# A change to a kernel

A Trainium2 kernel in raw Bass. Each change is traced through the code before it is run; then its result is given, and at the end why.

## The inputs

From the reference program:

~~~python
D_MODEL = 2048
BATCH = 1
SEQ = 256
DEPTH = 1
CTX_LEN = 256
GRID_W = 64
MIX_WIDTH = D_MODEL
MLSTM_HEAD_DIM = 128
MLSTM_HEADS = (MIX_WIDTH // 2) // MLSTM_HEAD_DIM
MLSTM_WIDTH = MLSTM_HEADS * MLSTM_HEAD_DIM
MLSTM_CHUNK = 128
DIFF_V_DIM = 128
DIFF_QK_DIM = DIFF_V_DIM // 2
DIFF_HEADS = (MIX_WIDTH - MLSTM_WIDTH) // DIFF_V_DIM
DIFF_WIDTH = DIFF_HEADS * DIFF_V_DIM
ROPE_FREQS = DIFF_QK_DIM // 4
ROPE_BASE = 10000.0
Q_BLOCK = 128
D_FF = 5632
CONV_W = 3
N_MOD = 6
EPS = 1e-6
OFF_MQ = 0
OFF_MK = MLSTM_WIDTH
OFF_MV = 2 * MLSTM_WIDTH
OFF_MO = 3 * MLSTM_WIDTH
OFF_MG = 4 * MLSTM_WIDTH
OFF_DQ = OFF_MG + 4 * MLSTM_HEADS
OFF_DK = OFF_DQ + DIFF_HEADS * 2 * DIFF_QK_DIM
OFF_DV = OFF_DK + DIFF_HEADS * 2 * DIFF_QK_DIM
IN_COLS = OFF_DV + DIFF_WIDTH
DEPTH_2 = 2
ROPE_THETA = 10000.0
GQA_HEADS = 8
GQA_KV_HEADS = 2
GQA_GROUP = GQA_HEADS // GQA_KV_HEADS
GQA_HEAD_DIM = 128
GQA_WIDTH = GQA_HEADS * GQA_HEAD_DIM
MLA_HEADS = 8
MLA_NOPE_DIM = 128
MLA_ROPE_DIM = 64
def setup_inputs(seed=0):
    out = dict(first_inputs(seed))
    for name, value in second_inputs(seed + 1).items():
        if name != "x":
            out[name + "_2"] = value
    return out
def setup_inputs(seed=0):
    import zlib
    import numpy as np
    out = dict(_drawn_inputs(seed))
    spreads = {}
    factors = {'g_pre_mix': 4.003,
     'g_post_mix': 3.4,
     'conv_qk_b': 8.0,
     'g_mlstm': 6.493,
     'lambda_q1': 8.0,
     'lambda_k1': 2.952,
     'lambda_q2': 2.944,
     'g_diff': 4.935,
     'g_pre_ffn': 2.818,
     'g_post_ffn': 3.78,
     'conv_ffn_b': 7.447,
     'ctx_2': 4.299,
     'b_ada_2': 8.0,
     'norm_g_2': 8.0,
     'q_gain_2': 8.0,
     'k_gain_2': 8.0,
     'cq_gain_2': 8.0,
     'ckv_gain_2': 8.0,
     'w_uq_2': 3.735,
     'final_g_2': 2.911}
    for name, (base, spread) in spreads.items():
        noise = np.random.default_rng([zlib.crc32(name.encode()), seed]).standard_normal(out[name].shape)
        drawn = base * np.exp(spread * noise) if base else spread * noise
        out[name] = __import__('jax').numpy.asarray(drawn.astype(out[name].dtype))
    for name, factor in factors.items():
        out[name] = (out[name] * factor).astype(out[name].dtype)
    return out
~~~

## The kernel

This version passes the check below. Parts that the changes do not touch are left out, as marked.

~~~python
import math
from contextlib import ExitStack
import numpy as np
import concourse.bass as bass
from concourse import mybir
F32 = mybir.dt.float32
F32R = mybir.dt.float32r
I32 = mybir.dt.int32
ACT = mybir.ActivationFunctionType
ALU = mybir.AluOpType
AX_X = mybir.AxisListType.X
P = 128
D = 2048
KT = D // P
LAT_TILES = (0, 1)
ALL_TILES = (0, 1, 2, 3)
CTX_TILES = (2, 3)
TOK = 4 * P
HEADS = 8
HD = 128
# ... lines 21 to 29 left out
SPLIT_SLOTS = 4
# ... lines 31 to 77 left out
    def __init__(self, kind, w, ktiles, col, width, tiles, lhs, act, dve, pe=None, pool=None, store=None):
        self.kind, self.w, self.ktiles, self.col, self.width = kind, w, ktiles, col, width
        self.tiles, self.lhs = tiles, lhs
# ... lines 81 to 97 left out
        self.order = list(range(self.n_units))
# ... lines 99 to 112 left out
        self.steps = steps
        self.hooks = hooks
# ... lines 115 to 118 left out
        self.early = 0
        self.ready = None
# ... lines 121 to 148 left out
def build(nc, A):
    ctx = ExitStack()
    with ctx:
# ... lines 152 to 236 left out
        lat_lo = sem("lat_lo")
# ... lines 238 to 276 left out
        a_out = sem("a_out")
# ... lines 278 to 290 left out
        order = {"act": act_order, "dve": dve_order, "pool": pool_order}
        def chain(eng, who, ins):
            counts[who] += 1
            ins.then_inc(order[who], 1)
            eng.wait_ge(order[who], counts[who])
        x_spill = nc.dram_tensor("x_spill", [2 * P, D], F32, kind="Internal").ap()
        xc_spill = nc.dram_tensor("xc_spill", [2 * P, D], F32, kind="Internal").ap()
        gate_rows = nc.dram_tensor("gate_rows", [5, D], F32, kind="Internal").ap()
# ... lines 299 to 307 stand in the diff
        acc_turned = [0, 0]
        def number_units(steps):
            for g, j in steps:
                g.slots.append(counted["slot"])
                landings[counted["slot"] % RAW_SLOTS] += 16 if g.pick is None else 16 * UNIT_K
# ... lines 313 to 334 left out
        def gemms(mains, sums=(), lead=8, tail=3, rest=4, side=None, first=None, then=None, start=(), hooks=None, hosts=None, prev=(), fill=0, ready=None, late=None, needs=None):
# ... lines 336 to 350 left out
            steps, place_of = list(start), []
# ... lines 352 to 356 left out
            for i, m in enumerate(sums):
# ... lines 358 to 363 left out
                n = mains.index(alone[at][0]) if at < len(alone) else len(mains) - 1
# ... lines 365 to 371 left out
                first_at = steps.index((m, 0))
# ... lines 373 to 384 left out
            phase.ready = ready
            if fill:
                program[-1][2].fill_next = (phase, fill)
            program.append(("gemms", None, phase))
# ... lines 389 to 408 left out
        def head_norms(dve, parts, stats, scratch, after=None):
# ... lines 410 to 412 left out
            for x, _ in parts:
# ... lines 414 to 416 left out
                yield
                chain(dve, "dve", dve.reduce_sum(ms[:, at_:at_ + n], sq, AX_X))
                chain(dve, "dve", dve.tensor_scalar(ms[:, at_:at_ + n], ms[:, at_:at_ + n], 1.0 / d, None, ALU.mult))
                yield
# ... lines 421 to 424 left out
            yield
            at_ = 0
            for x, gain in parts:
                for h in range(x.shape[1]):
# ... lines 429 to 434 left out
                    if h % 4 == 3:
                        yield
                at_ += x.shape[1]
            chain(dve, "dve", last)
            yield
        def rope_parts(x, n, half, cos, sin, s1, s2):
# ... lines 441 to 452 left out
            def join(dve):
# ... lines 454 to 490 left out
        V_GMIX, V_GFFN, V_NORM = 64, 80, (96, 112)
# ... lines 492 to 533 left out
        stage(early={"act": s0_act_loads}, pool=s0_pool, pe=s0_pe, act=s0_act, dve=s0_dve)
        neg_lam = lam[:, 5:6]
        tc = {"pe": 5, "act": 3, "dve": 6, "pool": 0}
        def step(who, n=1):
# ... lines 538 to 540 left out
        def mod_groups(w, b, pair, vecs):
            out = []
            for q in range(D // 512):
                for blk, vec in vecs:
# ... lines 545 to 564 left out
                    def dve(e, g, i=i, vec=vec, q=q):
                        e.wait_ge(mod_out, i + 1)
                        turned = banks[g.bank + 1][:, :].rearrange("p (k r) -> p k r", r=P)
# ... lines 568 to 578 left out
        def sum_groups(w, b, pair, blk, vec=None, both=0, row=None, gain=None):
            out = []
            for half in range(D // FMA_W):
# ... lines 582 to 588 left out
                turned = max(acc_used[a] for a in mine)
# ... lines 590 to 594 left out
                def pool(e, mine=mine, turned=turned, zeroed=zeroed, col=col, row0=row0, half=half):
                    if turned:
                        e.wait_ge(sum_out, turned)
# ... lines 598 to 658 left out
                def dve(e, g, mine=mine, half=half, row0=row0):
# ... lines 660 to 672 left out
                    ready = row0 if gain is None else row0 + 2
                    if ready:
                        e.wait_ge(rows_stored, 16 * ready)
# ... lines 676 to 700 left out
        fill = {}
        n_seen = {"k": KT, "sq": 1, "res": 0}
        def join_hooks(steps, parts):
            hooks = {"pe": {}, "act": {}, "dve": {}, "pool": {}}
            for who, at, what in parts(lambda g, j: steps.index((g, j))):
                hooks[who].setdefault(at, []).append(what)
            return hooks
        def norm_join(group0, X, nt, z, tmp, hi, lo, gain, v_shift, v_scale, pre, late, spin):
            kb = n_seen["k"]
            n_seen["k"] += KT
# ... lines 711 to 713 left out
            zb = n_seen["z"] = n_seen.get("z", -KT // 2) + KT // 2
            def scale_dve(q):
                def dve(e):
                    if q >= 2:
                        e.wait_ge(norm_tr, kb + 2 * q - 2)
                    for t in range(nt):
                        last = e.tensor_scalar(z[:, q % 2, t, :], X[:, t, 2 * P * q:2 * P * q + 2 * P], tiny[:, 56 + t:57 + t], None, ALU.mult)
# ... lines 721 to 732 left out
            def spin_pe(e):
                before = group0.banks_from
                e.wait_ge(evac_act, before.number + 1)
                e.wait_ge(evac_dve, before.number + 1)
                for _ in range(spin):
                    e.matmul(banks[group0.bank + 3][:, :], ident, cst[:, 0:512], start=True, stop=True)
# ... lines 739 to 748 left out
            scales = n_seen["scale"] = n_seen.get("scale", 0) + 1
# ... lines 750 to 761 left out
            def cast_pool(q):
                def pool(e):
                    k = 2 * q + 1
                    e.wait_ge(norm_aff, kb + k + 1)
                    e.tensor_copy(hi[:, k, 0:w], tmp[:, k % 4, 0:w]).then_inc(norm_hi, 1)
                return pool
            def split_dve(q):
                def dve(e):
                    for k in (2 * q, 2 * q + 1):
                        if k % 2:
                            e.wait_ge(norm_hi, (kb + k + 1) // 2)
                        else:
                            e.wait_ge(norm_aff, kb + k + 1)
                            chain(e, "dve", e.tensor_copy(hi[:, k, 0:w], tmp[:, k % 4, 0:w]))
                        e.tensor_tensor(lo[:, k, 0:w], tmp[:, k % 4, 0:w], hi[:, k, 0:w].bitcast(F32),
                                        ALU.subtract).then_inc(norm_split, 1)
                return dve
            def hooks(steps):
                def parts(at):
                    yield "act", 0, pre["act"]
                    yield "dve", 0, first_dve
                    yield "pool", 0, pre["pool"]
                    yield "pe", 0, spin_pe
                    for q in range(KT // 2):
                        yield "pe", at(group0, max(q - 1, 0)), turn_pe(q)
                        later = 0 if q < 2 else at(group0, 7) + 1 if q == 7 else at(group0, q + 1)
                        yield "act", later, affine_act(q)
                        yield "pool", later, cast_pool(q)
                        yield "dve", later, split_dve(q)
                        if q + 2 < KT // 2:
                            yield "dve", later, scale_dve(q + 2)
                return join_hooks(steps, parts)
            def ready(e, k):
                e.wait_ge(norm_split, kb + k + 1)
            return hooks, ready
        def turn_piece(X, tiles, k, hi, lo, scale):
            n = n_seen["lat"] = n_seen.get("lat", 0) + 1
            w = P * len(tiles)
            def pe(e, bank):
                e.wait_ge(lat_lo, n - 1)
                for t in range(len(tiles)):
                    mm = e.transpose(bank[:, P * t:P * t + P], X[:, t, P * k:P * k + P], ident)
                mm.then_inc(lat_tr, 1)
            def act(e, bank):
                e.wait_ge(lat_tr, n)
                e.activation(hi[:, k, 0:w], bank[:, 0:w], ACT.Copy, scale=vecT[:, scale + k:scale + k + 1]).then_inc(lat_hi, 1)
            def dve(e, bank):
                e.wait_ge(lat_hi, n)
                e.scalar_tensor_tensor(lo[:, k, 0:w], bank[:, 0:w], vecT[:, scale + k:scale + k + 1],
                                       hi[:, k, 0:w].bitcast(F32), ALU.mult, ALU.subtract).then_inc(lat_lo, 1)
            return pe, act, dve
        def rows_piece(X, hi, lo):
            n = n_seen["lat"] = n_seen.get("lat", 0) + 1
            def pe(e, bank):
                e.wait_ge(lat_lo, n - 1)
                for t in range(4):
                    mm = e.transpose(bank[:, P * t:P * t + P], X[:, t, :], ident)
                mm.then_inc(lat_tr, 1)
            def act(e, bank):
                e.wait_ge(lat_tr, n)
                e.activation(hi[:, :], bank[:, :], ACT.Copy).then_inc(lat_hi, 1)
            def dve(e, bank):
# ... lines 824 to 830 stand in the diff
            b0 = 4 - 4 * (counted["main"] % 2)
            w = P * nt
            def turn_pe(q):
# ... lines 834 to 839 stand in the diff
                            e.wait_ge(cat_lo_done, base + i - 3)
                        for t in range(nt):
                            mm = e.transpose(banks[b0 + i % 4][:, P * t:P * t + P], X[:, t, P * k:P * k + P], ident)
                        mm.then_inc(cat_tr, 1)
                return pe
            def hi_act(q):
                def act(e):
                    for i in (2 * q, 2 * q + 1):
                        e.wait_ge(cat_tr, base + i + 1)
                        e.activation(hi[:, 2 * order[q] + i % 2, 0:w], banks[b0 + i % 4][:, 0:w], ACT.Copy).then_inc(cat_hi_done, 1)
                return act
            def lo_dve(q):
                def dve(e):
                    for i in (2 * q, 2 * q + 1):
                        k = 2 * order[q] + i % 2
                        e.wait_ge(cat_hi_done, base + i + 1)
                        e.tensor_tensor(lo[:, k, 0:w], banks[b0 + i % 4][:, 0:w], hi[:, k, 0:w].bitcast(F32),
                                        ALU.subtract).then_inc(cat_lo_done, 1)
                return dve
            def hooks(steps):
                def parts(at):
                    for q in range(KT // 2):
                        yield "pe", at(group0, max(q - 2, 0)), turn_pe(q)
                        later = at(group0, 7) + 1 if q == 7 else at(group0, q + 1)
                        yield "act", later, hi_act(q)
                        yield "dve", later, lo_dve(q)
                    if more is not None:
                        yield from more(at)
                return join_hooks(steps, parts)
            def ready(e, k):
                e.wait_ge(cat_lo_done, base + k + 1)
            def turned(e):
                e.wait_ge(cat_tr, base + KT)
            return hooks, ready, turned
        def act_copies(dst, func=ACT.Copy):
            def act(e, g):
                for j, t in enumerate(g.tiles):
# ... lines 877 to 880 left out
        def dve_copies(dst):
            def dve(e, g):
                for j, t in enumerate(g.tiles):
# ... lines 884 to 887 left out
        def proj(w, ktiles, col, width, tiles, lhs, dst):
            return Group("A", w, ktiles, col, width, tiles, lhs, act_copies(dst), dve_copies(dst))
        def proj_act(w, ktiles, col, width, tiles, lhs, dst):
            def act(e, g):
                for j, t in enumerate(g.tiles):
# ... lines 893 to 896 left out
            return Group("A", w, ktiles, col, width, tiles, lhs, act, dve)
        a_items, a_heads, a_kheads = [0], [0], [0]
        def attention(nheads, qtiles, key_tiles, comps, scale, q_of, k_of, v_of, out_of, bufs, group=1, pool=None, extra={}, ahead=0, probs_free=None):
# ... lines 900 to 902 left out
            N = len(items)
            ib, hb, kb = a_items[0], a_heads[0], a_kheads[0]
            a_items[0] += N
# ... lines 906 to 913 left out
            if C == 2:
                q_bank, k_bank, scores_banks, turned, products = banks[7], banks[1], ((2, 3), (4, 5)), (0, 0), (6, 6)
            else:
                q_bank, k_bank, scores_banks, turned, products = banks[0], banks[1], ((2,), (3,)), (4, 5), (6, 7)
# ... lines 918 to 932 left out
            def pe_scores(e, i):
                h, n = items[i]
                gi = ib + i
# ... lines 936 to 945 left out
            def pe_turn(e, i):
                gi = ib + i
# ... lines 948 to 950 left out
                for j in range(nk):
                    mm = e.transpose(banks[turned[i % 2]][:, P * j:P * j + P], Pb[:, i % 2, 0, P * j:P * j + P], ident)
                mm.then_inc(a_tr, 1)
            def pe_pv(e, i):
                h, n = items[i]
                gi = ib + i
                e.wait_ge(a_trcopy, gi + 1)
                if i >= lag:
                    e.wait_ge(a_out, gi - lag + 1)
# ... lines 960 to 963 left out
            def pe(e):
                for s in range(-3, N + 1):
                    if s in extra:
                        e.wait_ge(a_kcopy, kidx(items[min(s + 2, N - 1)][0]) + 1)
                        extra[s][0](e, k_bank)
                    if 0 <= s + 3 < N and items[s + 3][1] == 0:
                        pe_prep(e, items[s + 3][0])
                    if 0 <= s + 2 < N:
                        pe_scores(e, s + 2)
                    if 0 <= s < N:
# ... lines 974 to 976 left out
            def act_kcopy(e, h):
                e.wait_ge(a_prep, hb + h + 1)
                if h >= 2 * group:
                    e.wait_ge(a_scores, ib + (h - group) * nq)
# ... lines 981 to 995 left out
            def act_trcopy(e, i):
# ... lines 997 to 1000 left out
                e.activation(PT[:, i % 2, 0:keys], banks[turned[i % 2]][:, 0:keys], ACT.Copy).then_inc(a_trcopy, 1)
# ... lines 1002 to 1014 left out
            def dve_qcopy(e, h):
                e.wait_ge(a_prep, hb + h + 1)
                if h >= 2:
                    e.wait_ge(a_scores, ib + (h - 1) * nq)
                last = e.tensor_scalar(qT[:, h % 2, 0:nq * P], q_bank[:, 0:nq * P], scale, None, ALU.mult)
                last.then_inc(a_qcopy, 1)
            def dve_max(e, i):
                e.wait_ge(a_scores, ib + i + 1)
                if i >= 4:
                    e.wait_ge(a_out, ib + i - 3)
# ... lines 1025 to 1027 left out
            def dve_probs(e, i):
                e.wait_ge(a_exp, ib + i + 1)
# ... lines 1030 to 1036 left out
            def dve_out(e, i):
                h, n = items[i]
                e.wait_ge(a_pv, ib + i + 1)
                e.wait_ge(a_probs, ib + i + 1)
                o = out_of(h, qtiles[n])
                e.tensor_scalar(o, banks[products[i % 2]][:, 0:P], stat(i, 0, 2), None, ALU.mult).then_inc(a_out, 1)
            def dve(e):
                for s in range(-3, N + 1):
                    if 0 <= s + 3 < N and items[s + 3][1] == 0:
# ... lines 1046 to 1048 left out
                    if 0 <= s + 2 < N:
                        dve_max(e, s + 2)
                    if 0 <= s + 1 < N:
                        dve_probs(e, s + 1)
                    if 0 <= s - 1 < N:
                        dve_out(e, s - 1)
                    for n in range(ahead):
                        if s == N - 2 * (ahead - n) + 1:
                            fill["dve"](e, n)
            stage(fill=ahead, pe=pe, act=act, dve=dve, pool=pool or (lambda e: None))
        a_splits = [0]
        def queries_nope_rope(q_bank, nq, qn, qr_of, q_hi, q_lo, qr, k_hi, k_lo, kr_hi, kr_lo):
            ib, hb, sb = a_items[0], a_heads[0], a_splits[0]
            w = nq * P
            n_qr = n_seen["a_qr"] = n_seen.get("a_qr", 0) + 1
# ... lines 1064 to 1069 left out
            def act(e, h):
                if h >= 2:
                    e.wait_ge(a_scores, ib + (h - 1) * nq)
# ... lines 1073 to 1100 left out
        def queries_grouped(q_bank, k_bank, nq, q_of, k_of, scale, q_hi, q_lo, k_hi, k_lo, k_free):
            ib, hb, sb = a_items[0], a_heads[0], a_splits[0]
            khb = n_seen.setdefault("khi", 0)
            a_kheads[0] += HEADS // 4
            n_seen["khi"] += HEADS // 4
            w = nq * P
            def pe(e, h):
                if h % 4 == 0:
                    if h > 0:
                        e.wait_ge(lat_lo, k_free)
# ... lines 1111 to 1117 left out
            def act(e, h):
# ... lines 1119 to 1121 left out
                if h >= 2:
                    e.wait_ge(a_scores, ib + (h - 1) * nq)
# ... lines 1124 to 1136 left out
        def layer_attention(entry, qtiles, keys_of, queries, v_of, out_of, bufs, gates, gate_col, gates_out, extra={}, ahead=0, probs_free=None):
            prep_pe, prep_act, prep_dve, scores, _ = queries
            free, last_group, last_sum = entry
# ... lines 1140 to 1142 left out
            N = len(items)
            ib, hb, kb = a_items[0], a_heads[0], a_kheads[0]
            a_items[0] += N
            a_heads[0] += HEADS
            a_splits[0] += HEADS
            score_banks, turned, products = (free, free + 1), (4 - free, 5 - free), (6 - free, 7 - free)
            extra_bank = banks[free + 3]
            lead = 4 if nq == 2 else 6
            gb = n_seen.setdefault("gate_heads", 0)
            n_seen["gate_heads"] += HEADS // 2
            def pool(e):
                if last_sum is not None:
                    e.wait_ge(sum_out, last_sum.number + 1)
                e.wait_ge(*gates_out)
                for h in range(HEADS):
                    if h >= 2:
                        e.wait_ge(a_out, ib + (h - 1) * nq)
                    c = gate_col + HD * h
                    e.dma_start(gates[:, h % 2, :, :], g_spill[0:P * nq, c:c + HD].rearrange("(t p) d -> p t d", p=P)
                                ).then_inc(gh_landed[h % 2], 16)
            def span_of(i):
                tiles = keys_of(qtiles[items[i][1]])
                return tiles, slice(P * tiles[0], P * tiles[-1] + P), P * len(tiles)
            def new_head(s):
                return 0 <= s + lead < N and items[s + lead][1] == 0
            def pe_scores(e, i):
# ... lines 1169 to 1173 left out
                if i >= 2:
                    e.wait_ge(a_exp, ib + i - 1)
                scores(e, banks[score_banks[i % 2]][:, 0:keys], h, slice(P * n, P * n + P), c).then_inc(a_scores, 1)
            def pe_turn(e, i):
                e.wait_ge(a_exp, ib + i + 1)
# ... lines 1179 to 1181 left out
                if i >= 2:
                    e.wait_ge(a_trcopy, ib + i - 1)
                for j in range(len(span_of(i)[0])):
                    mm = e.transpose(banks[turned[i % 2]][:, P * j:P * j + P], Pb[:, i % 2, P * j:P * j + P], ident)
                mm.then_inc(a_tr, 1)
            def pe_pv(e, i):
                tiles = span_of(i)[0]
                e.wait_ge(a_trcopy, ib + i + 1)
                if i >= 2:
                    e.wait_ge(a_out, ib + i - 1)
                for j, t in enumerate(tiles):
                    mm = e.matmul(banks[products[i % 2]][:, 0:P], PT[:, i % 2, P * j:P * j + P], v_of(items[i][0], t),
                                  start=j == 0, stop=j == len(tiles) - 1)
                mm.then_inc(a_pv, 1)
            def pe(e):
                for s in range(-lead, N + 1):
# ... lines 1198 to 1202 left out
                    if 0 <= s + 2 < N:
# ... lines 1204 to 1206 left out
                    if 0 <= s < N:
                        pe_turn(e, s)
                    if 0 <= s - 1 < N:
# ... lines 1210 to 1213 left out
            def act_exp(e, i):
                keys = span_of(i)[2]
                e.wait_ge(a_max, ib + i + 1)
                if i == 0 and probs_free is not None:
                    e.wait_ge(*probs_free)
                if i >= 2:
                    e.wait_ge(a_tr, ib + i - 1)
                e.activation(Pb[:, i % 2, 0:keys], banks[score_banks[i % 2]][:, 0:keys], ACT.Exp,
                             bias=stat(i, 0), accum_out=stat(i, 1)).then_inc(a_exp, 1)
            def act_trcopy(e, i):
                keys = span_of(i)[2]
                e.wait_ge(a_tr, ib + i + 1)
                if i >= 2:
                    e.wait_ge(a_pv, ib + i - 1)
                e.activation(PT[:, i % 2, 0:keys], banks[turned[i % 2]][:, 0:keys], ACT.Copy).then_inc(a_trcopy, 1)
            def act(e):
                for s in range(-lead, N + 1):
                    if 0 <= s + 1 < N:
# ... lines 1232 to 1234 left out
                    if 0 <= s < N:
# ... lines 1236 to 1238 left out
                    for n in range(ahead):
                        if s == N - 2 * (ahead - n):
                            fill["act"](e, n)
            def dve_max(e, i):
                e.wait_ge(a_scores, ib + i + 1)
                if i >= 4:
                    e.wait_ge(a_out, ib + i - 3)
                e.reduce_max(stat(i, 0), banks[score_banks[i % 2]][:, 0:span_of(i)[2]], AX_X, negate=True).then_inc(a_max, 1)
            def dve_sums(e, i):
                e.wait_ge(a_exp, ib + i + 1)
                e.reciprocal(stat(i, 2), stat(i, 1)).then_inc(a_probs, 1)
            def dve_out(e, i):
# ... lines 1251 to 1255 left out
                e.wait_ge(a_pv, ib + i + 1)
                e.wait_ge(a_probs, ib + i + 1)
                e.scalar_tensor_tensor(o, product, stat(i, 2), gates[:, h % 2, n, :], ALU.mult, ALU.mult).then_inc(a_out, 1)
            def dve(e):
                for s in range(-lead, N + 1):
                    if s in extra:
                        extra[s][2](e, extra_bank)
                    if 0 <= s + 2 < N:
                        dve_max(e, s + 2)
                    if 0 <= s + 1 < N:
                        dve_sums(e, s + 1)
                    if 0 <= s - 1 < N:
                        dve_out(e, s - 1)
                    if new_head(s) and s > -lead:
                        prep_dve(e, items[s + lead][0])
# ... lines 1271 to 1277 stand in the diff
        mods = mod_groups(w_mod, b_mod, 0, [(0, 0), (1, 1)])
        w_ada, b_ada = A["w_ada_2"], A["b_ada_2"]
        sums_mix = sum_groups(w_mod, b_mod, 0, 2, row=0, gain=A["g_post_mix"][0])
        rows_mix = n_rows[0]
# ... lines 1282 to 1377 left out
        gs = []
        for q in range(2):
            gs.append(proj(w_in, KT, OFF_DQ + 512 * q, 512, LAT_TILES, lhs1,
                           lambda t, q=q: o1[:, t, 1024 + 512 * q:1536 + 512 * q]))
        for q in range(2):
            gs.append(proj(w_in, KT, OFF_DK + 512 * q, 512, ALL_TILES, lhs1, lambda t, q=q: dk[:, t, 512 * q:512 * q + 512]))
        for q in range(2):
            gs.append(proj(w_in, KT, OFF_DV + 512 * q, 512, ALL_TILES, lhs1, lambda t, q=q: dv[:, t, 512 * q:512 * q + 512]))
        rs1 = place("b1_rs1", [P, 1024], W0 + 48 * KB)
        rs2 = place("b1_rs2", [P, 1024], W0 + 52 * KB)
        dq0, dq1, dk0, dk1 = gs[0:4]
        dk_group = dk1
        def drope_dve(e):
            e.wait_ge(evac_act, dk_group.number + 1)
            e.wait_ge(evac_dve, dk_group.number + 1)
            for src in (o1[:, :, 1024:2048], dk[:, :, :]):
                for t in LAT_TILES:
# ... lines 1395 to 1405 left out
                    yield
                    chain(e, "dve", e.tensor_tensor(x3, x3, cosv.unsqueeze(1).broadcast_to([P, 16, 64]), ALU.mult))
                    yield
                    chain(e, "dve", e.tensor_tensor(src[:, t, :], src[:, t, :], rs1[:, :], ALU.add))
        def rows_out(e):
            e.wait_ge(rows_stored, 16 * rows_mix)
        whole = lambda g: [(g, j) for j in range(g.n_units)]
# ... lines 1413 to 1424 left out
        hooks = {"pe": {}, "act": {}, "dve": {}, "pool": {}}
        def hook(hooks, who, at, what):
            hooks[who].setdefault(at, []).append(what)
# ... lines 1428 to 1942 left out
        stage(fill=SPLIT_SLOTS, pe=m_pe, act=m_act, pool=m_pool, dve=m_dve)
# ... lines 1944 to 1980 left out
        def residual(last_group, u, X, out, junk, need, ctx_done=None):
# ... lines 1982 to 2048 left out
        def up_group(j, half, conv):
# ... lines 2050 to 2066 left out
            def turned(e):
# ... lines 2068 to 2112 left out
        gs = []
# ... lines 2114 to 2168 left out
        def layer(l, RA, RB, X, pre_norm, prev, late):
            last = l == 1
            tag = f"l{l}"
            qt = LAT_TILES if last else ALL_TILES
            nq = len(qt)
            hi = place(tag + "_hT_hi", [P, KT, TOK], RA, F32R)
            lo = place(tag + "_hT_lo", [P, KT, TOK], RA + 32 * KB, F32R)
# ... lines 2176 to 2222 left out
            gs = [Group("A", w, KT, 1024, 512, ALL_TILES, lhs, kv_act, kv_dve)]
# ... lines 2224 to 2230 left out
            for i, (c, dcol) in enumerate(((1536, 0), (2048, 512), (3648, 1024), (4160, 1536))):
                n = n_gst[0]
                n_gst[0] += 1
                def g_act(e, g, i=i, n=n):
                    if n >= 2:
                        e.wait_ge(g_stored[n % 2], 16 * (n // 2))
                    for j, t in enumerate(g.tiles):
# ... lines 2238 to 2246 left out
                gs.append(Group("A", w, KT, c, 512, qt, lhs, g_act, g_dve, store=g_pool))
# ... lines 2248 to 2258 left out
            q_group, kr_group = gs[2], gs[5]
            for g in gs[0:-1]:
# ... lines 2261 to 2264 left out
            join, ready_norm = norm_join(gs[0], X, 4, z, tmp, hi, lo, V_NORM[l], 6 + 3 * l, 7 + 3 * l,
                                         dict(pre_norm, pool=norm_pool), late, 4 if last else 7)
            rs_now = n_seen["rs"] = n_seen.get("rs", 0) + 1
            scaled_now = n_seen["scaled"] = n_seen.get("scaled", 0) + nl
# ... lines 2269 to 2306 left out
            def in_hooks(steps):
                hooks = join(steps)
                hook(hooks, "dve", main_units(steps, 1, q_group), heads_rsqrt)
                hook(hooks, "dve", main_units(steps, 2, q_group), heads_rsqrt_rest)
                qh = [q[:, t, :].rearrange("p (n d) -> p n d", d=HD) for t in qt]
                kh = [k[:, t, :].rearrange("p (n d) -> p n d", d=HD) for t in range(4)]
                qs = [(qh[t][:, h, :], y_h[:, 8 * t + h:8 * t + h + 1]) for t in qt for h in range(8)]
# ... lines 2314 to 2331 left out
            gemms(gs, sums_g0 + sums_l1[0] if not last else sums_g1, then=gates_stored,
                  hosts=None if last else [(5, 15), (26, 17), (45, 14), (63, 12)],
                  hooks=in_hooks, ready=ready_norm, prev=prev, fill=3, late=late)
            kr_hi = place(tag + "_kr_hi", [P, TOK], RB + 60 * KB, F32R)
            kr_lo = place(tag + "_kr_lo", [P, TOK], RB + 62 * KB, F32R)
            pieces = [turn_piece(cq, qt, k_, cqT_hi, cqT_lo, V_CQ[l]) for k_ in range(4)]
# ... lines 2338 to 2340 left out
            keys_of = lambda t: ALL_TILES if t in LAT_TILES else CTX_TILES
# ... lines 2342 to 2345 left out
            in_last, in_before, in_phase = gs[-1], gs[-2], program[-1][2]
            in_sum = sums_g1[-1] if last else sums_l1[0][-1]
            free = 4 - in_last.bank
            queries = queries_grouped(banks[free + 2], banks[free + 3], nq, lambda h, n: q[:, n, HD * h:HD * h + HD],
                                      lambda hk, t: k[:, t, HD * hk:HD * hk + HD], HD ** -0.5, *gbufs, n_seen["lat"] - (len(pieces) if last else 0))
            g_prep_pe, g_prep_act, g_prep_dve = queries[0:3]
            n_heads = n_seen["heads_done"] = n_seen.get("heads_done", 0) + 1
# ... lines 2353 to 2360 left out
            def first_head_dve(e):
                e.wait_ge(unit_used, in_last.units[-1] + 1)
                g_prep_dve(e, 0)
            def exp_table(e):
                chain(e, "act", e.activation(tiny[:, 126:127], tiny[:, 127:128], ACT.Exp))
            hook(in_phase.hooks, "pe", in_phase.steps.index((in_last, 4)), first_head_pe)
# ... lines 2367 to 2373 stand in the diff
                            gates, 0, (g_stored[1], 16 * (n_gst_now // 2 - 1)), extra={FIRST + n: p for n, p in enumerate(pieces)}, ahead=3)
            k_hi = place(tag + "_k_hi", [P, HEADS, TOK], RB, F32R)
            k_lo = place(tag + "_k_lo", [P, HEADS, TOK], RB + 16 * KB, F32R)
            qn = place(tag + "_qn", [P, HEADS, P * nq], RB + 32 * KB)
            qr_dup = [o[:, t, 1024:2048].rearrange("p (h c d) -> p h c d", c=2, d=64) for t in range(nq)]
# ... lines 2379 to 2382 left out
            def q_nope(h0):
# ... lines 2384 to 2389 left out
                g = Group("B", A["w_uq_2"][l], 4, 0, 512, qt, (cqT_hi, cqT_lo), act, dve)
                g.pick = (192, 0, HD, h0, 4)
                return g
            def q_rope():
                def act(e, g):
                    for j, t in enumerate(g.tiles):
# ... lines 2396 to 2403 left out
                g = Group("A", A["w_uq_2"][l], 4, 0, 512, qt, (cqT_hi, cqT_lo), act, dve)
                g.pick = (192, HD, 64, 0, HEADS)
                return g
            def k_nope(h0):
                kn = n_seen["k_nope"] = n_seen.get("k_nope", 0) + 4
# ... lines 2409 to 2423 left out
            def v_part(h0, how):
                g = how(A["w_ukv_2"][l], 4, 0, 512, ALL_TILES, (ckT_hi, ckT_lo), lambda t: vm[:, t, HD * h0:HD * h0 + 512])
                g.pick = (256, HD, HD, h0, 4)
                return g
            gs = [q_nope(0), q_nope(4), q_rope(), k_nope(0), k_nope(4), v_part(0, proj), v_part(4, proj)]
            uq_group = gs[2]
            for g in gs[0:6]:
# ... lines 2431 to 2433 left out
            def qr_hooks(steps):
# ... lines 2435 to 2438 left out
                    x_ = qr_dup[t][:, :, 0, :]
                    parts += rope_parts(x_, HEADS, 32, cst[:, c:c + 32], cst[:, c + 32:c + 64], sc1[:, :], sc2[:, :])
                    parts.append(lambda e, t=t: chain(e, "dve", e.tensor_copy(qr_dup[t][:, :, 1, :], qr_dup[t][:, :, 0, :])))
                parts.append(lambda e: e.sem_inc(rope_done, 1))
# ... lines 2443 to 2449 stand in the diff
                  place(tag + "_mqr", [P, 2, TOK], RB + 56 * KB, F32R))
            mbufs = (place(tag + "_mP", [P, 2, TOK], T + 8 * KB), place(tag + "_mPT", [P, 2, TOK], T + 12 * KB))
            up_last, up_before, up_phase = gs[-1], gs[-2], program[-1][2]
            free = 4 - up_last.bank
            queries = queries_nope_rope(banks[free + 2], nq, qn, lambda h, n: o[:, n, 1024 + HD * h:1024 + HD * h + HD], *mq, k_hi, k_lo, kr_hi, kr_lo)
            m_prep_pe = queries[0]
            first_rope_act, first_nope_act, first_rope_dve, first_nope_dve = queries[4]
# ... lines 2457 to 2459 left out
                e.wait_ge(evac_dve, up_before.number + 1)
                m_prep_pe(e, 0)
            def products_done(e):
                e.wait_ge(unit_used, up_last.units[-1] + 1)
# ... lines 2464 to 2470 stand in the diff
            c_hi = place(tag + "_cat_hi", [P, KT, P * nq], RB, F32R)
            c_lo = place(tag + "_cat_lo", [P, KT, P * nq], RB + 8 * KB * nq, F32R)
            gate = place(tag + "_gate", [P, 1 if last else 2, D], RA + 32 * KB)
            n_gate = 1 if last else 2
# ... lines 2475 to 2478 left out
            def res_pool(e):
                load_gate(e)
                turned(e)
# ... lines 2482 to 2490 left out
            n_res = n_seen.setdefault("out", 0)
            n_seen["out"] += 4 * nq
            def res_act(i):
                def act(e, g):
                    for j, t in enumerate(g.tiles):
# ... lines 2496 to 2500 left out
            def res_dve(i):
                def dve(e, g):
# ... lines 2503 to 2506 left out
                    for j, t in enumerate(g.tiles):
# ... lines 2508 to 2542 left out
                return dve
            gs = [Group("A", A["w_out_2"][l], KT, 512 * i, 512, qt, (c_hi, c_lo), last_act if last and i == 3 else res_act(i),
                        last_dve if last and i == 3 else res_dve(i)) for i in range(4)]
            if last:
                gs[3].tail = SPLIT_SLOTS
# ... lines 2548 to 2554 stand in the diff
                e.wait_ge(evac_act, out_group.number + 1)
                chain(e, "dve", e.reduce_sum(tiny[:, 112:112 + nq], tiny[:, 0:4 * nq].rearrange("p (t i) -> p t i", i=4), AX_X))
                rsqrt(e, tiny[:, 112:112 + nq], tiny[:, 56:56 + nq], tiny[:, 64:64 + nq], 1.0 / D)
            if not last:
                sums_l1[1][1].late = True
                for g in gs[0:3]:
                    g.leave_units = 3
                gemms(gs, sums_l1[1], hosts=[(2, 12), (18, 13)], hooks=join, ready=ready_cat)
# ... lines 2563 to 2566 left out
                return Xr, dict(act=lambda e: None, dve=sums_in, pool=spill), gs[2:4]
            def fin_hooks(steps):
                hooks = join(steps)
                for i in range(3):
                    hook(hooks, "dve", main_units(steps, 2, gs[i]), final(i))
                return hooks
            gemms(gs, [], lead=6, hooks=fin_hooks, ready=ready_cat)
# ... lines 2574 to 2580 left out
        def split_early(e, phase, split, n):
            for g, j in phase.steps[:n]:
                split(e, g, j)
            phase.early = n
        def split_and_leave(e, who, phase, split, leave, side=None):
            work = None
            hooks = phase.hooks.get(who, {})
            for at, (g, j) in enumerate(phase.steps + [(None, 0)]):
                for piece in phase.ahead_of_leaves[who] if g is None else ():
# ... lines 2590 to 2592 left out
                for m in phase.row_leaves.get(at, []) if who == "dve" else ():
                    m.copy_rows(e, m)
                for done in phase.leaves[who].get(at, []):
# ... lines 2596 to 2600 left out
                if g is not None and at >= phase.early:
# ... lines 2602 to 2607 left out
        def barrier(e, who, n, wait=True):
            if who == "pool":
                e.sem_inc(stage_done, 1)
            else:
                e.drain().then_inc(stage_done, 1)
            if wait:
                e.wait_ge(stage_done, 4 * n)
        def walk(e, who, do_gemms, split=None):
            n_bar = 0
            pending = False
            for at, (kind, how, what) in enumerate(program):
                if kind == "gemms":
# ... lines 2620 to 2626 stand in the diff
                    pending = False
                    if ready is not None:
                        phase = program[at + 1][2]
                        phase.ready = ready
                        fill[who] = lambda e, phase=phase: split_early(e, phase, split, AHEAD)
                    if ahead:
                        phase = program[at + 1][2]
                        phase.early = ahead
                        fill[who] = lambda e, n, phase=phase: split(e, *phase.steps[n])
                    if early is not None and who in early:
# ... lines 2637 to 2644 stand in the diff
            for phase in [what for kind, _, what in program if kind == "gemms"]:
                for g, j in phase.steps:
                    s = g.slots[j]
                    if s == 3:
                        for t in range(4):
# ... lines 2650 to 2658 left out
                    r = slice(UNIT_K * P * g.order[j], UNIT_K * P * (g.order[j] + 1))
# ... lines 2660 to 2749 left out
        def pe_unit(e, g, j, ready=None, tiles=None):
# ... lines 2751 to 2755 left out
            hi, lo = slot(w_hi[u % SPLIT_SLOTS], g.width), slot(w_lo[u % SPLIT_SLOTS], g.width)
            for kk in range(UNIT_K):
                k = UNIT_K * g.order[j] + kk
                first, last = UNIT_K * j + kk == 0, UNIT_K * j + kk == g.ktiles - 1
                if ready is not None:
                    ready(e, UNIT_K * j + kk)
                if g.kind == "A":
                    xh, xl = g.lhs
                    for q, t in enumerate(g.tiles):
                        if tiles is not None and t not in tiles:
# ... lines 2766 to 2768 left out
                        e.matmul(o, xh[:, k, tok], hi[:, kk, :], start=first, stop=False)
                        e.matmul(o, xh[:, k, tok], lo[:, kk, :], start=False, stop=False)
                        mm = e.matmul(o, xl[:, k, tok], hi[:, kk, :], start=False, stop=last)
                else:
                    xh, xl = g.lhs
                    n = P * len(g.tiles)
                    for q in range((g.width + P - 1) // P):
# ... lines 2776 to 2778 left out
                        e.matmul(o, hi[:, kk, c], xh[:, k, 0:n], start=first, stop=False)
# ... lines 2780 to 2790 left out
        def _(pe):
# ... lines 2792 to 2810 left out
            def do(e, phase):
                hooks = phase.hooks.get("pe", {})
                held = []
# ... lines 2814 to 2855 left out
~~~

## The check

Each version is built for the chip and then run in the instruction-level simulator with its race detector on. The run must end, and the outputs must be finite and agree with the reference within bounds. A version can fail by a data race, a semaphore race, a deadlock, NaN or inf, wrong values, a read of memory that it has not written, or a refusal by the build. The simulator fills memory that was never written with NaN and refuses most reads of bytes that still belong to an earlier tile.

## Change 1, to the kernel above

~~~diff
--- before.py
+++ after.py
@@ -299,9 +299,9 @@
         g_spill = nc.dram_tensor("g_spill", [TOK, 2 * HEADS * HD], F32, kind="Internal").ap()
         program = []
         stage_count = [0]
-        def stage(early=None, ready=None, fill=0, joined=False, **engines):
+        def stage(early=None, ready=None, fill=0, joined=False, runs_on=False, **engines):
             stage_count[0] += 1
-            program.append(("stage", (early, ready, fill, joined), engines))
+            program.append(("stage", (early, ready, fill, joined, runs_on), engines))
         counted = {"main": 0, "slot": 0, "unit": 0, "fma": 0, "sum": 0, "group": 0, "mod": 0, "plain": 0, "rows": 0}
         slot_free = []
         landings = [0] * RAW_SLOTS
@@ -824,7 +824,7 @@
                 e.wait_ge(lat_hi, n)
                 e.tensor_tensor(lo[:, :], bank[:, :], hi[:, :].bitcast(F32), ALU.subtract).then_inc(lat_lo, 1)
             return pe, act, dve
-        def turn_join(group0, X, tiles, hi, lo, order, held=0, more=None):
+        def turn_join(group0, X, tiles, hi, lo, order, held=0, more=None, rows_out=0):
             base = n_seen.setdefault("cat", 0)
             n_seen["cat"] += KT
             nt = len(tiles)
@@ -834,6 +834,8 @@
                 def pe(e):
                     if held and order[q] < held:
                         e.wait_ge(mix_done, 1)
+                    if rows_out and q in (0, KT // 4):
+                        e.wait_ge(a_out, rows_out if q else rows_out - 1)
                     for i in (2 * q, 2 * q + 1):
                         k = 2 * order[q] + i % 2
                         if i >= 4:
@@ -1271,7 +1273,8 @@
                     for n in range(ahead):
                         if s == N - 2 * (ahead - n) + 1:
                             fill["dve"](e, n)
-            stage(fill=ahead, joined=True, pe=pe, act=act, dve=dve, pool=pool)
+            stage(fill=ahead, joined=True, runs_on=True, pe=pe, act=act, dve=dve, pool=pool)
+            return ib + N
         w_mod, b_mod = A["w_mod"][0], A["b_mod"]
         x1 = place("b1_x", [P, 4, D], W0)
         x_dram, ctx_dram = A["x"][0], A["ctx"][0]
@@ -2367,7 +2370,7 @@
             hook(in_phase.hooks, "act", in_phase.steps.index((in_last, 7)), first_head_act)
             in_phase.ahead_of_leaves["dve"].append(first_head_dve)
             hook(in_phase.hooks, "act", len(in_phase.steps), exp_table)
-            layer_attention((free, in_last, in_sum), qt, keys_of, queries,
+            heads_out = layer_attention((free, in_last, in_sum), qt, keys_of, queries,
                             lambda h, t: v[:, t, HD * (h // 4):HD * (h // 4) + HD],
                             lambda h, t: o[:, t, HD * h:HD * h + HD],
                             (place(tag + "_gP", [P, 2, TOK], RA + 20 * KB), place(tag + "_gPT", [P, 2, TOK], RA + 28 * KB)),
@@ -2443,7 +2446,10 @@
                 hook(hooks, "dve", main_units(steps, 1, uq_group), qr_ready)
                 for n, part in enumerate(parts):
                     hook(hooks, "dve", main_units(steps, 1 + min(n // 2, 3), uq_group), part)
+                hook(hooks, "pe", 0, lambda e: e.wait_ge(lat_lo, latents))
+                hook(hooks, "pe", steps.index((gs[1], 0)), lambda e: e.wait_ge(a_out, heads_out))
                 return hooks
+            latents = n_seen["lat"]
             gemms(gs, hooks=qr_hooks)
             T = RA + 48 * KB
             mq = (place(tag + "_mq_hi", [P, 2, TOK], T, F32R), place(tag + "_mq_lo", [P, 2, TOK], T + 4 * KB, F32R),
@@ -2464,7 +2470,7 @@
             hook(up_phase.hooks, "pe", up_phase.steps.index((up_last, 1)), first_rope_pe)
             up_phase.ahead_of_leaves["act"] += [first_rope_act, products_done, first_nope_act]
             up_phase.ahead_of_leaves["dve"] += [first_rope_dve, first_nope_dve]
-            layer_attention((free, up_last, None), qt, keys_of, queries,
+            all_out = layer_attention((free, up_last, None), qt, keys_of, queries,
                             lambda h, t: vm[:, t, HD * h:HD * h + HD],
                             lambda h, t: o[:, t, 1024 + HD * h:1024 + HD * h + HD], mbufs,
                             gates, 1024, (g_stored[1], 16 * (n_gst_now // 2)), ahead=3)
@@ -2548,7 +2554,7 @@
             out_group = gs[3]
             def loads_at(at):
                 yield "pool", at(gs[0], 7) + 1, res_pool
-            join, ready_cat, turned = turn_join(gs[0], o, qt, c_hi, c_lo, list(range(8)), more=loads_at)
+            join, ready_cat, turned = turn_join(gs[0], o, qt, c_hi, c_lo, list(range(8)), more=loads_at, rows_out=all_out)
             def sums_in(e, meanwhile=None):
                 if meanwhile is not None:
                     meanwhile(e)
@@ -2620,7 +2626,7 @@
                     do_gemms(e, what)
                     pending = True
                 else:
-                    early, ready, ahead, joined = how
+                    early, ready, ahead, joined, runs_on = how
                     if pending and not joined:
                         n_bar += 1
                         barrier(e, who, n_bar)
@@ -2637,8 +2643,9 @@
                         early[who](e)
                     if who in what:
                         what[who](e)
-                    n_bar += 1
-                    barrier(e, who, n_bar, wait=who != "pe" or ready is None)
+                    if not runs_on:
+                        n_bar += 1
+                        barrier(e, who, n_bar, wait=who != "pe" or ready is None)
         block = ctx.enter_context(nc.Block())
         @block.sync
         def _(sp):
~~~

### Trace

1. Hunks in order.
 - `stage` gains `runs_on`, stored in the tuple.
 - `turn_join` gains `rows_out`.
 - `turn_pe(q)` gains a PE wait on `a_out` at q = 0 (`rows_out - 1`) and q = 4 (`rows_out`). It touches banks `b0 + i % 4` and tile `X`, which is `o`.
 - `layer_attention` sets `runs_on=True` and returns `ib + N`.
 - The grouped attention's return becomes `heads_out`.
 - `qr_hooks` adds two PE waits: `lat_lo >= latents` at step 0, and `a_out >= heads_out` at `(gs[1], 0)`.
 - The second attention's return becomes `all_out`.
 - `turn_join` of the output projection gets `rows_out=all_out`.
 - `walk` unpacks five fields and skips the trailing barrier (`stage_done`) when `runs_on`.

2. Barrier bookkeeping. `barrier` waits for `4 * n` and four walkers increment once each. `runs_on` is the same for all of them, so `n_bar` stays equal everywhere. Only `stage` appends stage tuples in the printed code, now with five fields. No count mismatch arises.

3. Values of the new targets. `a_items[0] += N` follows the read of `ib`, and `a_out` rises once per item, so `ib + N` is the count after the last `dve_out`. In layer 0, nq = 4 and the printed head loops give N = 32 items; in the last layer, nq = 2 and N = 16. Both are even. `latents` is read after the definition of `qr_hooks` but before `gemms(gs, hooks=qr_hooks)`, so the closure has its value. DVE performs the extra pieces inside its attention loop, which does not depend on the later PE hook. No cycle is visible.

4. Grouped attention into the up phase, PSUM. Take `in_last.bank` = 4, so `free` = 0: scores in banks 0 and 1, query and key/extra banks 2 and 3, turned 4 and 5, products 6 and 7. Groups alternate halves, so the first up group takes 0..3. Does its first matmul meet a live score bank? `pe_turn` waits `a_exp >= ib + i + 1` for the last item too, and exp itself waited on `a_max`; both score readers are finished. The extra pieces' reads of the extra bank are covered by `lat_lo >= latents`. Group two takes 4..7: `pe_pv` waited on `a_trcopy`, and the new hook waits for every `a_out`. This half closes.

5. SBUF in the same place. `k_hi`, `k_lo` and `qn` are written by evacuations that follow PE group results. The Trainium skill states that matmuls start and complete in program order, so the attention's PE reads are over by then. The placements of the grouped query/key buffers are left out; no finding rests on them.

6. Pool across the removed barrier. Which wait kept the gate tile safe? In the first attention, Pool does `if h >= 2: e.wait_ge(a_out, ib + (h - 1) * nq)`. With nq = 4 the last trip, h = 7, waits for `ib + 24`, meaning heads 0..5 are out. Heads 6 and 7 still have to read `gates[:, 0]` and `gates[:, 1]`. Formerly Pool then waited at the barrier, behind DVE's `drain`. Now it goes through the up phase, whose printed gemms call has no sums, and enters the second attention. There `last_sum` is None; it waits only on `g_stored[1]`, and for h = 0 and 1 issues `e.dma_start(gates[:, h % 2, :, :], ...)` into the same `gates`, with no `a_out` wait.

7. Does anything printed order that DMA after heads 6 and 7? `g_stored[1]` counts stores of the in phase, not attention output. The `a_out` waits added by the change are on PE, not Pool. Pool's own gemms walk is left out, so a wait there cannot be excluded. On the printed lines the new DMA overwrites `gates[:, 0]` while DVE's `scalar_tensor_tensor(... gates[:, h % 2, n, :] ...)` for head 6 is still to come. It also raises `gh_landed[0]` unordered with DVE's consumption, and `gh_landed[1]` may have head 7's load and the new head 1's load in flight together. That is a data race with a semaphore race beside it.

8. Second attention into the output projection. Let `up_last.bank` = 4, `free` = 0: products are banks 6 and 7, and item i uses `products[i % 2]`. The next main group takes half 0, and `b0 = 4 - 4 * (counted["main"] % 2)` gives the other half, 4. The mirrored parity gives `free` = 4, products 2 and 3, `b0` = 0: the same relation.

9. First trips of `turn_pe`. The hook position is `at(group0, max(q - 2, 0))`, so q = 0, 1 and 2 are all at step 0.
 - q = 0: waits `a_out >= all_out - 1`; i = 0 and 1 write banks 4 and 5. The turned copies there were waited for by `pe_pv`.
 - q = 1: `q in (0, KT // 4)` is `q in (0, 4)`, so there is no `a_out` wait. i = 2 writes bank 6 and i = 3 writes bank 7. `if i >= 4` is false, so no `cat_lo_done` wait either.
 - q = 2: i = 4 and 5 wait on `cat_lo_done`.
 - q = 4: waits for `all_out`, before columns 1024 and up.

10. Is bank 6 or 7 still live at q = 1? Item N - 2 is even and used bank 6; `all_out - 1` covers it. Item N - 1 (31 or 15) is odd and used bank 7. `dve_out(N - 1)` reads that bank after `a_pv`, and only its completion brings `a_out` to `all_out`. PE has not waited for that value when i = 3 transposes into `banks[b0 + 3]`, bank 7. PE order puts the write after its own `pe_pv(N - 1)` but says nothing about DVE's read. Before the change, the barrier after the stage separated them.

11. Would DVE's own order help? DVE issues `dve_out` before its join hooks, but PE's i = 3 needs no DVE event later than item N - 2. The transpose can overwrite the product before it is read. The Trainium skill's PSUM page also says that a TensorE write and a VectorE read in one bank and quadrant at once raise a collision. The suspicion stands.

12. Rows of `o`. The first eight transposed blocks cover columns 0..1023, written by the first attention and behind `heads_out`. The later eight cover columns 1024 and up, behind the wait at q = 4. `c_hi` over `k_hi` is written after a transpose that follows all PE score reads. These close.

13. Weighing. The fault of steps 9 to 11 is in printed lines, the bank numbering of groups aside: an unordered PE write to the last product's bank. The gate overwrite of steps 6 and 7 comes earlier in the program, unless a hidden Pool wait covers it, and also starts as an unordered access to memory, with the semaphore overlap as its companion. The forecast is a data race reported by the detector, with a semaphore race on `gh_landed` the next likeliest report.

Verdict before the run: it fails with a data race (chance of passing: 6 in 100).

### Result

The version failed with a data race.

~~~text
RaceCondition: Single-core race (core 0)
WRITE(l0_gates_171) without proper synchronization with prior op WRITE(l0_gates_171) that updates gh_landed0 to 64, but this WRITE only waited on gh_landed0 >= 48. Both are SDMA packets (numbered per (queue, engine) ring, over the whole run, in the order their producers registered them): prior is packets on SWDGE queue 0 (qPoolDynamic) engines 0,1,2,3,4,5,6,7,8,9,10,11,12,13,14,15 (#91 on engine 0); current is packets on SWDGE queue 0 (qPoolDynamic) engines 0,1,2,3,4,5,6,7,8,9,10,11,12,13,14,15 (#93 on engine 0): same ring (engine 0), but no packet from #91 up to (not including) #93 carries DM [cut]
Prior Instruction I-13859 :  PL DMACopy wait:S[a_out]>=36 out=[dt.float32@l0_gates_171_set:[[1024, 128], [128, 4], [1, 128]]] in=[dt.float32@g_spill_set+768:[[2048, 128], [262144, 4], [1, 128]]] queue=qPoolDynamic mode=Copy oob_is_err=True cce_op=AluOpType.bypass single_packet=False ant_dge_precooked=False  update:S[gh_landed0]+=16
Current Instruction I-13863 :  PL DMACopy wait:S[g_stored1]>=32 out=[dt.float32@l0_gates_171_set:[[1024, 128], [128, 4], [1, 128]]] in=[dt.float32@g_spill_set+1024:[[2048, 128], [262144, 4], [1, 128]]] queue=qPoolDynamic mode=Copy oob_is_err=True cce_op=AluOpType.bypass single_packet=False ant_dge_precooked=False  update:S[gh_landed0]+=16
~~~

## Trying a fix

Steps 6 and 7 found it: prior is head 6's load (column 768, `a_out>=36`, bringing `gh_landed0` to 64), current is the second attention's head 0 (column 1024), waiting on `g_stored1>=32` only. The message is cut. Steps 9 to 11's bank needs mending too, as does Pool's `load_gate`.

~~~diff
--- before.py
+++ after.py
@@ -835,5 +835,5 @@
                     if held and order[q] < held:
                         e.wait_ge(mix_done, 1)
-                    if rows_out and q in (0, KT // 4):
+                    if rows_out and q in (0, 1):
                         e.wait_ge(a_out, rows_out if q else rows_out - 1)
                     for i in (2 * q, 2 * q + 1):
@@ -1158,6 +1158,5 @@
                 e.wait_ge(*gates_out)
                 for h in range(HEADS):
-                    if h >= 2:
-                        e.wait_ge(a_out, ib + (h - 1) * nq)
+                    e.wait_ge(a_out, ib + (h - 1) * nq)
                     c = gate_col + HD * h
                     e.dma_start(gates[:, h % 2, :, :], g_spill[0:P * nq, c:c + HD].rearrange("(t p) d -> p t d", p=P)
@@ -2484,4 +2483,5 @@
             need3 = aux_total(2)
             def res_pool(e):
+                e.wait_ge(a_out, all_out)
                 load_gate(e)
                 turned(e)
~~~

In layer 0 the second attention starts at `ib` = 48, so its first two loads wait for 44 and 48, the ends of heads 6 and 7. Bank 7 is written only after `all_out`, which also covers q = 4. Pool's gate load waits for the same count. All three counts come from DVE work already under way, so no cycle appears. The main risk is another access in left-out lines that relied on the removed barriers. Chance of passing: 72 in 100.

The patched version failed with a data race.

~~~text
RaceCondition: Single-core race (core 0)
WRITE(acc1_59) without proper synchronization with prior op WRITE(l0_gates_171) that updates gh_landed0 to 128, but this WRITE only waited on gh_landed0 >= 112. The prior op is SDMA packets on SWDGE queue 0 (qPoolDynamic) engines 0,1,2,3,4,5,6,7,8,9,10,11,12,13,14,15 (#99 on engine 0).
Prior Instruction I-13878 :  PL DMACopy wait:S[a_out]>=68 out=[dt.float32@l0_gates_171_set:[[1024, 128], [128, 4], [1, 128]]] in=[dt.float32@g_spill_set+1792:[[2048, 128], [262144, 4], [1, 128]]] queue=qPoolDynamic mode=Copy oob_is_err=True cce_op=AluOpType.bypass single_packet=False ant_dge_precooked=False  update:S[gh_landed0]+=16
Current Instruction I-13883 :  PL Memset out=[dt.float32@acc1_59_set:[[1024, 128], [1, 1024]]] mode=Const constant=0  update:S[acc_zero]++1
~~~

### A second try, on top of the first

The first fault is gone: both attentions' gate loads now pass, and another fault that it hid shows. The first patch fell short by guarding Pool's accesses singly. The prior op is the second attention's head 6 load (column 1792, `a_out>=68`, which is 48 + 20), bringing `gh_landed0` to 128. The current op is Pool's memset of `acc1`, counted by `acc_zero`, likely from the sums hosted in the output projection; the conflict shows that `acc1` shares bytes with `gates`. Pool leaves its loop at h = 7 having waited for 72 only, so heads 6 and 7, items 72 to 79, may be unfinished, and `runs_on` removed the barrier behind it. Pool needs `ib + N` at the end of its attention code: that place precedes every later Pool access, whichever left-out line issues it.

~~~diff
--- before.py
+++ after.py
@@ -1162,4 +1162,5 @@
                     e.dma_start(gates[:, h % 2, :, :], g_spill[0:P * nq, c:c + HD].rearrange("(t p) d -> p t d", p=P)
                                 ).then_inc(gh_landed[h % 2], 16)
+                e.wait_ge(a_out, ib + N)
             def span_of(i):
                 tiles = keys_of(qtiles[items[i][1]])
~~~

With the wait for 80, the memset follows DVE's last read of `gates`, and through DVE's waits on the loads it follows heads 6 and 7's landings too. DVE reaches that count without later Pool work, as it did under the barrier, so no deadlock should arise. PE, ACT and DVE still run on without it. Accesses by those engines or SP in left-out lines that leaned on the barrier remain the risk. Chance of passing: 76 in 100.

The patched version passed the check.

The second run shows the first reported race gone with the first try's waits for heads 0 and 1, and the pass shows the second gone with `e.wait_ge(a_out, ib + N)` on Pool; the patched version was not run on a chip. DVE's waits on the loads, on which the second try rests, are in left-out lines. It orders more than needed: head 0's load needs 44 but waits for 48, so Pool's overlap with the last head goes. The first try's waits for heads 0 and 1 and in `res_pool` are now redundant; the latter guessed at the left-out `load_gate`. No run tests the q = 1 wait alone; the printed lines of `turn_pe` and `dve_out` call for it.

## Why change 1 failed

The rule is in the Trainium skill's DMA page: a shared queue does not order a later DMA's write after an earlier DMA's write; a wait that covers the earlier one's completion semaphore does. Before the change the stage barrier, behind DVE's `drain`, protected the slots that `if h >= 2` leaves unguarded.

The second run gives the same rule for memory that changes hands: whoever reuses the bytes, under any tile's name, must be ordered after the old tile's last load and last reader. Pool's program order alone does not make a memset follow the landing of a DMA that Pool issued.

A chip could be harmed: Pool can issue the load before DVE has consumed head 6's gates, whichever write lands first (not run).

The trace in hindsight. The forecast was right. Step 6 decided it: Pool's last wait is `ib + 24`, and heads 0 and 1 of the next attention have no wait on `a_out`. The trace put the DVE read first, while the run reported the two writes.

The printed wait of the second load, `g_stored1` only, and the report settle the doubt in step 7 about a hidden Pool wait.

The trace did not follow Pool out of the second attention into the output projection, where the next fault lay. The placement of `acc1` is left out, but Pool's short count at the loop's end is printed.

The fault of steps 9 to 11 (bank 7 at q = 1) was reported by no run. The patched version does not have it: q = 1 waits `a_out >= rows_out` before banks 6 and 7. Steps 4, 8 and 9 assume the bank numbering of groups, which is left out; step 5 leaves buffer placements open.

To carry over. When a barrier between two stages that share a double-buffered tile is removed, check the first trips of the second stage's loop: a guard such as `if h >= 2` there relied on the barrier, and each load needs a wait that covers the last reader of its own slot in the earlier stage. Check the end of the loop too: later writes to the same bytes, under another tile's name, need that wait as well.
